# A change to a kernel

A Trainium2 kernel in raw Bass. Each change is traced through the code before it is run; then its result is given, and at the end why.

## The inputs

From the reference program:

~~~python
D_MODEL = 1024
BATCH = 1
SEQ = 256
DEPTH = 2
N_MEM = 256
EPS = 1e-5
N_EVEN = (DEPTH + 1) // 2
N_ODD = DEPTH // 2
SSD_HEADS = 16
SSD_HEAD_DIM = 64
SSD_INNER = SSD_HEADS * SSD_HEAD_DIM
SSD_GROUPS = 2
SSD_STATE = 64
SSD_CONV = 4
SSD_CHUNK = 128
SSD_XBC = SSD_INNER + 2 * SSD_GROUPS * SSD_STATE
GLA_HEADS = 4
GLA_KEY = D_MODEL // 2
GLA_VAL = D_MODEL
GLA_HK = GLA_KEY // GLA_HEADS
GLA_HV = GLA_VAL // GLA_HEADS
GLA_RANK = 16
GLA_TAU = 16.0
GLA_CHUNK = 64
IN_SPLITS = (SSD_INNER, SSD_XBC, SSD_HEADS, GLA_KEY, GLA_KEY, GLA_VAL, GLA_RANK, GLA_VAL)
IN_WIDTH = sum(IN_SPLITS)
MIX_WIDTH = SSD_INNER + GLA_VAL
DIFF_HEADS = 8
DIFF_HEAD_DIM = 64
DIFF_V_DIM = 2 * DIFF_HEAD_DIM
DIFF_QK = DIFF_HEADS * 2 * DIFF_HEAD_DIM
DIFF_QKV = 2 * DIFF_QK + DIFF_HEADS * DIFF_V_DIM
Q_BLOCK = 128
X_HEADS = 4
X_HEAD_DIM = D_MODEL // X_HEADS
D_FF = 4 * D_MODEL
kernel_name = "hybrid_ssd_gla_diffattn_trunk"
~~~

The reference program's inputs, by name, type and shape:

~~~text
x: float32 [1, 256, 1024]
mem: float32 [1, 256, 1024]
ev_norm: float32 [1, 1024]
ev_w_in: float32 [1, 1024, 5408]
ev_conv_w: float32 [1, 4, 1280]
ev_conv_b: float32 [1, 1280]
ev_dt_bias: float32 [1, 16]
ev_a_log: float32 [1, 16]
ev_d_skip: float32 [1, 16]
ev_ssd_norm: float32 [1, 1024]
ev_gla_w2: float32 [1, 16, 512]
ev_gla_b: float32 [1, 512]
ev_gla_norm: float32 [1, 256]
ev_w_out: float32 [1, 2048, 1024]
od_norm: float32 [1, 1024]
od_w_qkv: float32 [1, 1024, 3072]
od_lam_q1: float32 [1, 64]
od_lam_k1: float32 [1, 64]
od_lam_q2: float32 [1, 64]
od_lam_k2: float32 [1, 64]
od_subln: float32 [1, 128]
od_w_o: float32 [1, 1024, 1024]
xa_norm: float32 [2, 1024]
xa_mem_norm: float32 [2, 1024]
xa_wq: float32 [2, 1024, 1024]
xa_wkv: float32 [2, 1024, 2048]
xa_wo: float32 [2, 1024, 1024]
mlp_norm: float32 [2, 1024]
mlp_w1: float32 [2, 1024, 4096]
mlp_w2: float32 [2, 4096, 1024]
final_norm: float32 [1024]
~~~

## The kernel

This version passes the check below. Parts that the changes do not touch are left out, as marked.

~~~python
import math
from contextlib import ExitStack
import concourse.bass as bass
import numpy as np
from concourse import mybir
F32 = mybir.dt.float32
F32R = mybir.dt.float32r
I32 = mybir.dt.int32
ALU = mybir.AluOpType
ACT = mybir.ActivationFunctionType
AX = mybir.AxisListType.X
P = 128
D = 1024
L = 256
NT = L // P
KT = D // P
EPS = 1e-5
FF = 4 * D
PIECES = 4
SH, SP_, SG, SN = 16, 64, 2, 64
XBC = SH * SP_ + 2 * SG * SN
# ... lines 22 to 27 left out
XH, XHD, NM = 4, 256, 256
Z0, XBC0 = 0, 1024
DT0 = XBC0 + XBC
Q0 = DT0 + SH
# ... lines 32 to 37 left out
for _name, _count in [("ev", 8), ("od", 8), ("xa0", 8), ("xa1", 8), ("mem0", 8), ("mem1", 8), ("mlp0", 8),
# ... lines 39 to 43 left out
NROW = 48 + 4 * DHD
C_ID, C_TRI, C_ONE, C_NEG = 0, P, 2 * P, 3 * P
NCONST = 3 * P + 16
LEVELS = [64, 32, 16, 8, 4, 2, 1]
REG = 16672
XB, CV, TT, ZZ, MM, GG, QK, VV = 0, 2592, 5152, 7712, 9760, 11808, 12576, 14624
XBW = L + TAPS - 1
XS, XDT, WX, YC = XB, TT, CV, CV + 1024
CC2, GXA, GXB, STT_, SXT, RR, OO = MM, TT, TT + 1024, CV, CV + 1024, ZZ, XB
MEM, FIN = VV, QK
DQ, DK, DV, BIAS, SC, AN, AT = 0, 2048, 4096, 6144, 8192, 12288, 13312
CQ, CP, CPT = 0, 2048, 4096
ROUNDS = [(1, 2, 0), (0, 4, 0), (1, 2, 4)]
AT_TILE0 = 8
def groups_of(w):
    out = []
# ... lines 60 to 62 left out
    def cross(layer):
        add(f"xk{layer}_", "T", w["xa_wkv"][layer], (0, 512))
        add(f"xv{layer}_", "N", w["xa_wkv"][layer], (1024, 1536))
    def tail(layer):
# ... lines 67 to 69 left out
        add(f"down{layer}_", "N", w["mlp_w2"][layer], (0, 512), range(0, FF, D))
# ... lines 71 to 91 left out
def trunk(nc, w):
    groups = groups_of(w)
    number = {g[0]: n for n, g in enumerate(groups)}
# ... lines 95 to 99 left out
    with ctx:
# ... lines 101 to 128 left out
        def sem(name):
            if name not in sems:
                sems[name] = ctx.enter_context(nc.semaphore(name))
            return sems[name]
        def after(name, n):
            family, base = stage.get(name, (name, 0))
            return sem(family), base + n
        with nc.sbuf_tensor("region", [P, REG], F32) as region:
            pass
        with nc.sbuf_tensor("hid_hi", [P, FF // P, L], F32R) as hid_hi, \
                nc.sbuf_tensor("hid_lo", [P, FF // P, L], F32R) as hid_lo:
# ... lines 140 to 144 left out
        x = sb("x", [P, NT, D])
        a_hi, a_lo = sb("a_hi", [P, KT, L], F32R), sb("a_lo", [P, KT, L], F32R)
        b_hi, b_lo = sb("b_hi", [P, KT, L], F32R), sb("b_lo", [P, KT, L], F32R)
        mem_t = sb("mem_t", [P, KT, NM])
        xk = sb("xk", [P, KT, NM])
        xv = sb("xv", [P, NM // P, D])
# ... lines 151 to 157 left out
        row = sb("row", [P, NROW])
# ... lines 159 to 164 left out
        rbc = {"n0": sb("rbc_x", [P, L]), "mem": sb("rbc_mem", [P, NM])}
        rbc["n1"] = rbc["n0"]
        L_ = [ctx.enter_context(nc.psum_tensor(f"lin{n}", [P, 512], F32)) for n in range(4)]
        X_ = [ctx.enter_context(nc.psum_tensor(f"mix{n}", [P, 512], F32)) for n in range(4)]
        def R(off, *dims):
            return bass.AP(tensor=region, offset=off, ap=[[REG, P], *[list(d) for d in dims]])
        small_at = {}
        def sm(name, n):
            if name not in small_at:
                small_at[name] = (sum(v[1] for v in small_at.values()), n)
            at, n = small_at[name]
            return small[:, at:at + n]
        ident, tri, ones = const[:, C_ID:C_ID + P], const[:, C_TRI:C_TRI + P], const[:, C_ONE:C_ONE + P]
        neghalf = const[:, C_NEG:C_NEG + 16]
        def col(name, k=0):
            return cols[:, COLS[name] + k:COLS[name] + k + 1]
# ... lines 181 to 205 left out
        def evac(g, b):
            return sem(f"evac{g % 2}{b}"), g // 2 + 1
        def tracker(eng, own):
            tally, last = {}, []
            def op(ins, name=None, value=None):
                name = name or own
                tally[name] = tally.get(name, 0) + 1
                s, v = after(name, value or tally[name])
                ins.then_inc(s, 1)
                last[:] = [s, v]
                return ins
            def settle():
                eng.wait_ge(last[0], last[1])
            def link(ins, name=None):
                op(ins, name)
                settle()
            return op, settle, link
        block = ctx.enter_context(nc.Block())
        @block.sync
        def _(e):
            def load(dst, src, name):
                e.dma_start(dst, src).then_inc(sem(name), 16)
            def weights(c):
                width = chunks[c][3]
                for j in range(PIECES):
# ... lines 231 to 233 left out
                    e.dma_start(raw[:, j, :, 0:width], piece_source(c, j)).then_inc(sem(f"raw_ready{j}"), 16)
# ... lines 235 to 240 left out
            load(R(MEM, (D, NT), (1, D)), w["mem"][0].rearrange("(t p) d -> p t d", p=P), "mem_loaded")
            load(row[:], w["row"].to_broadcast([P, NROW]), "row_loaded")
            load(w2g[:], w["gla_w2b"], "w2g_loaded")
            load(mask[:], w["mask"], "mask_loaded")
            for c in range(1, len(chunks)):
                weights(c)
                if c == first_chunk[number["dq0"]] + 1:
                    e.wait_ge(*after("group_done", number["down0_1"] + 1))
                    load(R(BIAS, (1, 2048)), w["bias"], "bias_loaded")
# ... lines 250 to 259 stand in the diff
            def take(b):
                if freed[b]:
                    e.wait_ge(*after(freed[b][0], freed[b][1]))
                return X_[b]
            def product(name, act, ready, per=2, before={}):
                g = number[name]
                _, mode, parts = groups[g]
                bank = banks_of(g)
                hi, lo = act
                if g >= 2:
                    for b in range(2):
                        s, v = evac(g - 2, b)
                        e.wait_ge(s, v)
                for n, (_, _, _, width) in enumerate(parts):
                    c = first_chunk[g] + n
                    for j in range(PIECES):
                        if n == len(parts) - 1 and j in before:
                            before[j]()
                        e.wait_ge(*after(ready, per * (PIECES * n + j + 1)))
                        e.wait_ge(*after("hi_ready", 4 * c + j + 1))
                        e.wait_ge(*after("lo_dve" if j % 2 == 0 else "lo_pool", 2 * c + j // 2 + 1))
                        begin, end = n == 0 and j == 0, n == len(parts) - 1 and j == PIECES - 1
                        if mode == "T":
                            for f in range(width // P):
                                out = bank[f // 2][:, (f % 2) * L:(f % 2 + 1) * L]
                                for kk in range(2):
                                    k = 2 * j + kk
                                    wh, wl = (t[:, j, kk, f * P:(f + 1) * P] for t in (w_hi, w_lo))
                                    e.matmul(out, wh, hi[:, k, :], start=begin and kk == 0 and f % 2 == 0,
                                             stop=False, skip_group_check=True)
                                    e.matmul(out, wh, lo[:, k, :], start=False, stop=False, skip_group_check=True)
                                    m = e.matmul(out, wl, hi[:, k, :], start=False, stop=end and kk == 1,
                                                 skip_group_check=True)
                        else:
                            for kk in range(2):
                                k = KT * n + 2 * j + kk
                                for t in range(NT):
                                    ah, al = (a[:, k, t * P:(t + 1) * P] for a in (hi, lo))
                                    out = bank[t][:, :]
                                    e.matmul(out, ah, w_hi[:, j, kk, :], start=begin and kk == 0, stop=False)
                                    e.matmul(out, ah, w_lo[:, j, kk, :], start=False, stop=False)
                                    m = e.matmul(out, al, w_hi[:, j, kk, :], start=False, stop=end and kk == 1)
                        m.then_inc(sem("group_done" if end else "mm_done"), 1)
            def product_pair(name, act, ready, before=({}, {})):
                g = number[name]
                hi, lo = act
                for n in range(2):
                    for j in range(PIECES):
# ... lines 308 to 326 left out
                        m.then_inc(sem("group_done" if end else "mm_done"), 1)
# ... lines 328 to 336 left out
            def turn_x(key, last, n):
                for t in range(NT):
                    e.wait_ge(*evac(last - 1 + n, t))
                turn(key, lambda t, k: x[:, t, k * P:(k + 1) * P], banks=(2 * n, 2 * n + 1))
# ... lines 341 to 351 left out
            A, B = (a_hi, a_lo), (b_hi, b_lo)
            e.wait_ge(*after("const_loaded", 16))
            e.wait_ge(*after("prow_loaded", 16))
            e.transpose(take(0)[:, 0:NCOLS], prow[:], const[0:NCOLS, 0:NCOLS]).then_inc(sem("cols_T"), 1)
# ... lines 356 to 361 left out
            def dt_and_gate():
# ... lines 363 to 371 left out
                m.then_inc(sem("dg_mm"), 1)
                freed[1] = ("dg_copy", 1)
            def glr_turn():
# ... lines 375 to 378 left out
                m.then_inc(sem("glr_T"), 1)
                freed[1] = ("glrt_ready", 1)
            def gate():
                e.wait_ge(*after("glrt_ready", 1))
                e.wait_ge(*after("w2g_loaded", 16))
                for t in range(NT):
                    e.matmul(take(2 + t)[:, :], glr_t[:, t * P:(t + 1) * P], w2g[:], start=True,
                             stop=True).then_inc(sem("g_mm"), 1)
# ... lines 387 to 390 left out
            def cumulate():
# ... lines 392 to 395 left out
                e.matmul(bank[:, 2 * SH:3 * SH], ones, la[:, 0:SH], start=True, stop=True).then_inc(sem("cum_mm"), 1)
                freed[2] = ("cum_ready", 1)
            def decay_rows(t):
                for b in range(4):
# ... lines 400 to 404 left out
                    m.then_inc(sem("cumb_mm"), 1)
                    freed[b] = ("seg", 4 * t + b + 1)
            def ssd_turn():
                e.wait_ge(*after("conv_silu", 1))
                for b in range(4):
# ... lines 410 to 413 left out
                    m.then_inc(sem("xs_T"), 1)
                    freed[b] = ("xs_ready", b + 1)
            def ssd_scores():
                for g in range(SG):
# ... lines 418 to 421 left out
                    e.matmul(bank[:, L:L + P], bt[lo_:hi_, P:L], ct[lo_:hi_, P:L], start=True,
                             stop=True).then_inc(sem("ssd_score"), 1)
                    freed[g] = ("ssd_g", 3 * (g + 1))
            def ssd_y(t):
                e.wait_ge(*after("ssd_m", 2 * (t + 1)))
                e.wait_ge(*after("xdt", 2))
                for b in range(2):
# ... lines 429 to 433 left out
                    m.then_inc(sem("y_mm"), 1)
                    freed[2 * t + b] = ("y_add", 2 * t + b + 1)
            def ssd_cross():
                e.wait_ge(*after("wx", 1))
                for g in range(SG):
                    e.matmul(take(g)[:, :], R(GG + g * 384 + P, (1, P)), R(WX + g * 512, (1, 512)), start=True,
                             stop=True).then_inc(sem("yc_mm"), 1)
# ... lines 441 to 446 left out
            def gla_cumulate():
                e.wait_ge(*after("sp_ready", 2))
                for b in range(2):
# ... lines 450 to 455 left out
                    m.then_inc(sem("gcum_mm"), 1)
                    freed[2 + b] = ("gcum", b + 1)
            def gla_diagonal():
                for n in ("q0", "k0"):
                    for b in range(2):
                        e.wait_ge(*evac(number[n], b))
                for t in range(NT):
# ... lines 463 to 467 left out
                    m.then_inc(sem("diag_mm"), 1)
                    freed[t] = ("gla_diag", t + 1)
            def level(n):
                buf = GXA if n % 2 == 0 else GXB
                e.wait_ge(*after("gx", n + 1))
                if n == 0:
# ... lines 474 to 477 left out
                    m.then_inc(sem("level_mm"), 1)
                    freed[0] = ("gla_cross", 1)
                    return
                for t in range(NT):
# ... lines 482 to 486 left out
                    m.then_inc(sem("level_mm"), 1)
                    freed[b] = ("gla_s", 2 * (n - 1) + t + 1)
            def turn_y():
                e.wait_ge(*after("yn", 4))
                turn("y", lambda t, k: R(XS + t * D + k * P, (1, P)))
            product("xk0_1", B, "mg0_lo", before={1: lambda: ssd_y(1), 2: ssd_cross, 3: gla_cumulate})
            product("xv0_0", B, "mg0_lo", before={0: gla_diagonal})
            product("xv0_1", B, "mg0_lo", before={0: lambda: level(0), 2: lambda: level(1)})
            product("v0", A, "n0_lo", before={0: lambda: level(2), 2: lambda: level(3)})
            product("v1", A, "n0_lo", before={0: lambda: level(4), 2: lambda: level(5)})
            product("r0", A, "n0_lo", before={0: lambda: level(6), 2: lambda: level(7)})
            product("r1", A, "n0_lo", before={1: turn_y})
            def gla_out():
                for n in ("v0", "v1"):
                    for b in range(2):
                        e.wait_ge(*evac(number[n], b))
                e.wait_ge(*after("gla_s", 14))
                for t in range(NT):
                    for b in range(2):
                        bank = take(2 * t + b)
                        for i in range(2):
                            h = 2 * b + i
                            out = bank[:, i * GV:(i + 1) * GV]
                            m = e.matmul(out, R(STT_ + t * 512 + h * P, (1, P)), R(VV + t * D + h * GV, (1, GV)),
                                         start=True, stop=t == 0)
                            if t == 1:
                                m = e.matmul(out, R(SXT + h * P, (1, P)), R(VV + h * GV, (1, GV)), start=False,
                                             stop=True)
                        m.then_inc(sem("o_mm"), 1)
                        freed[2 * t + b] = ("on", 2 * (2 * t + b + 1))
            def turn_o():
                e.wait_ge(*after("on", 8))
                turn("o", lambda t, k: R(OO + t * D + k * P, (1, P)))
# ... lines 520 to 526 stand in the diff
                        e.wait_ge(*evac(number[f"xq{l}_{hh}"], b))
                    for t in range(NT):
                        bank = take(2 * hh + t)
                        for i in range(2):
                            h = 2 * hh + i
                            for dd in range(2):
                                m = e.matmul(bank[:, i * NM:(i + 1) * NM], R(CQ + (2 * h + dd) * L + t * P, (1, P)),
                                             xk[:, 2 * h + dd, :], start=dd == 0, stop=dd == 1)
# ... lines 535 to 558 left out
                product(f"xq{l}_0", one, f"xn{l}_lo",
                        before={1: lambda: turn_x(f"xn{l}", number["outo1" if l == 0 else "dout1"], 1)})
                product(f"xq{l}_1", one, f"xn{l}_lo", before={1: lambda: scores(0), 3: lambda: p_turn(0)})
                values(0)
                scores(1)
                product_pair(f"xo{l}_0", two, f"c{l}_lo", ({2: lambda: p_turn(1), 3: lambda: values(1)},
                                                          {3: lambda: turn_x(f"mn{l}", number[f"xo{l}_1"], 0)}))
                product(f"up{l}_0", one, f"mn{l}_lo", before={1: lambda: turn_x(f"mn{l}", number[f"xo{l}_1"], 1)})
                for n in range(1, 8):
                    product(f"up{l}_{n}", one, f"mn{l}_lo")
                product(f"down{l}_0", (hid_hi, hid_lo), f"hid{l}", 1)
                product(f"down{l}_1", (hid_hi, hid_lo), f"hid{l}", 1,
                        before={1: lambda: turn_x("n1", number["down0_1"], 0)} if l == 0 else {})
            tail(0, B, A)
            def diff_scores(r):
                t, per, first = ROUNDS[r]
                keys = (t + 1) * P
                for n in (("dq0", "dk0"), ("dq1", "dk1"), ())[r]:
                    for b in range(2):
                        e.wait_ge(*evac(number[n], b))
                for b in range(4):
# ... lines 580 to 586 left out
                    m.then_inc(sem("d_score"), 1)
                    freed[b] = ("d_bias", 4 * r + b + 1)
            def diff_turn(r):
                e.wait_ge(*after("d_an", (4, 12, 16)[r]))
                for b in range(2):
# ... lines 592 to 595 left out
                    m.then_inc(sem("d_anT"), 1)
                    freed[b] = ("d_at", 2 * r + b + 1)
            def diff_out():
                for n in ("dv0", "dv1"):
                    for b in range(2):
                        e.wait_ge(*evac(number[n], b))
                e.wait_ge(*after("d_at", 6))
                for t in range(NT):
                    for b in range(2):
                        bank = take(2 * t + b)
                        for i in range(4):
                            h = 4 * b + i
                            for s in range(t + 1):
                                slot = AT_TILE0 + h if t == 0 else (2 * h + s if h < 4 else 8 + 2 * h + s)
                                m = e.matmul(bank[:, i * P:(i + 1) * P], R(AT + slot * P, (1, P)),
                                             R(DV + s * D + h * P, (1, P)), start=s == 0, stop=s == t)
                        m.then_inc(sem("do_mm"), 1)
                        freed[2 * t + b] = ("d_on", 2 * t + b + 1)
            def turn_d():
                e.wait_ge(*after("d_on", 4))
                turn("d", lambda t, k: R(SC + t * D + k * P, (1, P)))
            product("dq0", A, "n1_lo", before={1: lambda: turn_x("n1", number["down0_1"], 1)})
            product("dk0", A, "n1_lo", before={2: lambda: rows("n1", 2)})
            product("dq1", A, "n1_lo", before={1: lambda: diff_scores(0)})
            product("dk1", A, "n1_lo", before={2: lambda: diff_turn(0)})
            product("dv0", A, "n1_lo", before={1: lambda: diff_scores(1)})
            product("dv1", A, "n1_lo", before={3: lambda: diff_turn(1)})
            product("xk1_0", B, "mg1_lo", before={0: lambda: diff_scores(2)})
            product("xk1_1", B, "mg1_lo", before={1: lambda: diff_turn(2), 2: diff_out})
# ... lines 625 to 631 stand in the diff
            op, settle, link = tracker(e, "act_step")
            def split(c, before={}):
                for j in range(PIECES):
# ... lines 635 to 639 left out
                    e.wait_ge(sem(f"raw_ready{j}"), 16 * (c + 1))
                    if c > 0:
                        piece_free(e, c - 1, j)
                    op(e.activation(w_hi[:, j, :, 0:width], raw[:, j, :, 0:width], ACT.Copy), "hi_ready")
                if PIECES in before:
                    before[PIECES]()
            def ahead(name, before={}):
                g = number[name]
                n = len(groups[g][2])
                for i in range(n):
                    split(first_chunk[g] + i + 1, before if i == n - 1 else {})
                return g
            def done(g):
                e.wait_ge(*after("group_done", g + 1))
            def copy0(name, dst, scale=1.0, before={}):
                g = ahead(name, before)
                done(g)
                s, v = evac(g, 0)
                op(e.activation(dst, bank_view(g, 0, dst), ACT.Copy, scale=scale), s.name, v)
# ... lines 659 to 666 left out
            def hi_parts(key, act, gain, banks=range(4)):
                for b in banks:
                    e.wait_ge(*after(key + "_T", b + 1))
                    for kk in range(2):
                        k = 2 * b + kk
                        op(e.activation(act[:, k, :], X_[b][:, kk * L:(kk + 1) * L], ACT.Copy, scale=gain(k)),
                           key + "_hi")
            def squares_x(key, last, n):
                sumsq(key, [(2 * n + t, x[:, t, n * 512:(n + 1) * 512], evac(last - 1 + n, t)) for t in range(NT)])
# ... lines 676 to 693 left out
            def dg_copy():
                e.wait_ge(*after("dg_mm", 1))
                for t in range(NT):
                    ins = e.activation(dgs[:, t, :], X_[1][:, t * 32:(t + 1) * 32], ACT.Copy,
                                       scale=sm("n0_r", 2)[:, t:t + 1])
# ... lines 699 to 710 left out
            link(e.activation(junk[:], junk[:], ACT.Exp, scale=-1.0))
# ... lines 712 to 716 left out
            def ssd_exp(t):
                e.wait_ge(*after("seg_min", t + 1))
                link(e.activation(R(MM, (1, 2048)), R(MM, (1, 2048)), ACT.Exp), "ssd_exp")
            def tanh_gate(name, n, base, before={}):
                g = ahead(f"{name}{n}", before)
                done(g)
                for t in range(NT):
                    op(e.activation(R(base + t * D + n * 512, (1, 512)), banks_of(g)[t][:, :], ACT.Tanh,
                                    scale=sm("n0_hr", 2)[:, t:t + 1]), name + "_tanh")
            def conv_first(cs):
                for n in ("xbc0", "xbc1"):
                    for b in range(2):
                        e.wait_ge(*evac(number[n], b))
                e.wait_ge(*evac(number["xbc2"], 0))
                e.wait_ge(*after("half", 1))
                for c in cs:
                    op(e.activation(R(CV + c * L, (1, L)), R(XB + c * XBW, (1, L)), ACT.Identity,
                                    bias=half[:, 40 + c:41 + c], scale=half[:, c:c + 1]), "conv_first")
            def mem_copy(bs):
                for b in bs:
                    e.wait_ge(*after("mem_T", b + 1))
                    op(e.activation(mem_t[:, 2 * b:2 * b + 2, :], X_[b][:, :].rearrange("p (a b) -> p a b", a=2),
                                    ACT.Copy), "mem_copy")
            ahead("q0", {0: lambda: conv_first(range(5)), 1: lambda: conv_first(range(5, XT)), 3: decay_factors})
            ahead("k0", {0: lambda: ssd_exp(0), 1: lambda: mem_copy((0, 1)), 3: lambda: mem_copy((2, 3))})
            mem_hi(0)
            def conv_tanh():
                e.wait_ge(*after("conv", 10))
                op(e.activation(R(TT, (1, XT * L)), R(CV, (1, XT * L)), ACT.Tanh), "conv_tanh")
            tanh_gate("z", 0, ZZ, {2: conv_tanh})
            def xs_copy():
                for b in range(4):
# ... lines 749 to 755 stand in the diff
                op(e.activation(R(CC2, (1, 1024)), R(CC2 + 1024, (1, 1024)), ACT.Copy, scale=-1.0), "gneg")
            def gla_exp(n):
                buf = GXA if n % 2 == 0 else GXB
# ... lines 759 to 764 left out
            def y_squares():
                e.wait_ge(*after("yz", 2))
                sumsq("y", [(2 * t + g, R(XS + t * D + g * 512, (1, 512)), None) for t in range(NT) for g in range(SG)])
# ... lines 768 to 772 left out
            copy0("v0", R(VV, (1, 512)), rx[:, 0:1], {1: lambda: gla_exp(4), 3: lambda: gla_exp(5)})
            copy0("v1", R(VV + 512, (1, 512)), rx[:, 0:1], {1: lambda: gla_exp(6), 3: lambda: gla_exp(7)})
            tanh_gate("r", 0, RR)
            tanh_gate("r", 1, RR, {1: lambda: hi_parts("y", b_hi, lambda k: col("ssdn", k))})
# ... lines 777 to 784 left out
            ahead("outy1", {1: lambda: hi_parts("o", a_hi, lambda k: col("glan", k % 2))})
            ahead("outo0")
            def half_ready(key, last, dst, gain):
                def f():
# ... lines 789 to 795 stand in the diff
            def tail(l, one, two):
                rest(f"xn{l}", number["outo1" if l == 0 else "dout1"], one[0], lambda k: col(f"xa{l}", k))
                rs = sm(f"c{l}_sum", 8)
                def exps(hh):
                    for t in range(NT):
                        e.wait_ge(*after(f"c{l}_max", 2 * hh + t + 1))
                        for i in range(2):
                            n = t * XH + 2 * hh + i
                            op(e.activation(R(CP + n * NM, (1, NM)), X_[2 * hh + t][:, i * NM:(i + 1) * NM], ACT.Exp,
                                            bias=sm(f"c{l}_nmax", 8)[:, n:n + 1], scale=sm(f"xn{l}_s", 2)[:, t:t + 1],
                                            accum_out=rs[:, n:n + 1]), f"c{l}_exp")
                def pt_copy(hh):
                    for mt in range(2):
                        e.wait_ge(*after(f"c{l}_pT", 2 * hh + mt + 1))
                        op(e.activation(R(CPT + (mt * XH + 2 * hh) * L, (1, 512)), X_[2 * hh + mt][:, :], ACT.Copy),
                           f"c{l}_pt")
                def o_hi(hh):
                    for h in (2 * hh, 2 * hh + 1):
                        e.wait_ge(*after(f"c{l}_T", h + 1))
                        op(e.activation(two[0][:, 2 * h:2 * h + 2, :], X_[h][:, :].rearrange("p (a b) -> p a b", a=2),
                                        ACT.Copy), f"c{l}_hi")
# ... lines 817 to 821 left out
                ahead(f"xo{l}_1", {3: half_ready(f"mn{l}", number[f"xo{l}_1"], one[0], lambda k: col(f"mlp{l}", k))})
                rest(f"mn{l}", number[f"xo{l}_1"], one[0], lambda k: col(f"mlp{l}", k))
                for n in range(8):
                    g = ahead(f"up{l}_{n}")
                    done(g)
                    for b in range(2):
                        if n > 0:
                            e.wait_ge(*after("hid_sq", 16 * l + 2 * n + b - 1))
                        s, v = evac(g, b)
                        op(e.activation(junk[:, b, :], banks_of(g)[b][:, :], ACT.Relu), s.name, v)
                    for b in range(2):
                        e.wait_ge(*after("hid_sq", 16 * l + 2 * n + b + 1))
                        op(e.activation(hid_hi[:, 4 * n + 2 * b:4 * n + 2 * b + 2, :],
# ... lines 835 to 841 stand in the diff
            rest("n1", number["down0_1"], a_hi, lambda k: col("od", k))
            def lam_exp():
                e.wait_ge(*after("lam_dot", 1))
# ... lines 845 to 855 left out
            def at_copy(r):
                for b in range(2):
                    e.wait_ge(*after("d_anT", 2 * r + b + 1))
                    op(e.activation(R(AT + (2 * r + b) * 512, (1, 512)), X_[b][:, :], ACT.Copy), "d_at")
# ... lines 860 to 871 left out
                        e.wait_ge(*after("do_sum", b - 1))
                    op(e.activation(junk[:, b % 2, :], X_[b][:, :], ACT.Square), "do_sq")
            ahead("xk1_1", {1: lambda: at_copy(2), 2: do_squares})
# ... lines 875 to 883 stand in the diff
            def split(c, before={}):
                for j in range(PIECES):
                    if j in before:
# ... lines 887 to 895 left out
            def ahead(name, before={}):
                g = number[name]
                n = len(groups[g][2])
                for i in range(n):
                    split(first_chunk[g] + i + 1, before if i == n - 1 else {})
                return g
            def done(g):
                e.wait_ge(*after("group_done", g + 1))
            def copy1(name, dst, scale=None, before={}):
                g = ahead(name, before)
                done(g)
                s, v = evac(g, 1)
                src = bank_view(g, 1, dst)
                if scale is None:
                    op(e.tensor_copy(dst, src), s.name, v)
                else:
                    op(e.tensor_scalar(dst, src, scale, None, ALU.mult), s.name, v)
            def by_rows(name, dsts, key, scale=1.0, before={}):
# ... lines 914 to 917 left out
                for b, dst in enumerate(dsts):
                    s, v = evac(g, b)
                    op(e.scalar_tensor_tensor(out=dst, in0=bank_view(g, b, dst), scalar=scale, in1=r, op0=ALU.mult,
                                              op1=ALU.mult), s.name, v)
            def add_x(name, n, scale=None, before={}):
                add_bank(ahead(name, before), n, scale)
            def add_bank(g, n, scale=None):
# ... lines 925 to 933 left out
            def lo_parts(key, act, gain, banks=range(4)):
                for b in banks:
                    e.wait_ge(*after(key + "_hi", 2 * (b + 1)))
                    for kk in range(2):
                        k = 2 * b + kk
                        op(e.scalar_tensor_tensor(out=act[1][:, k, :], in0=X_[b][:, kk * L:(kk + 1) * L],
                                                  scalar=gain(k), in1=act[0][:, k, :].bitcast(F32), op0=ALU.mult,
                                                  op1=ALU.subtract), key + "_lo")
# ... lines 942 to 950 left out
            A, B = (a_hi, a_lo), (b_hi, b_lo)
# ... lines 952 to 1006 left out
            def conv(j):
                settle()
                for c in range(XT):
                    if j == 1:
                        e.wait_ge(*after("conv_first", c + 1))
                    dst = R(CV + c * L, (1, L))
                    op(e.scalar_tensor_tensor(out=dst, in0=R(XB + c * XBW + j, (1, L)), scalar=tap(j, c), in1=dst,
                                              op0=ALU.mult, op1=ALU.add), "conv" if j == TAPS - 1 else None)
            cc = sm("cc", 48)
            def cum_copy():
                e.wait_ge(*after("cum_mm", 1))
                link(e.tensor_copy(cc, X_[2][:, 0:48]), "cum_ready")
                link(e.tensor_tensor(sm("wts", 16), cc[:, 32:48], cc[:, 0:16], ALU.subtract), "cum_ready")
            def heads(ap, n=SP_):
                return ap.unsqueeze(2).to_broadcast([P, ap.shape[1], n])
            def decay(t):
                for b in range(4):
                    e.wait_ge(*after("cumb_mm", 4 * t + b + 1))
                    op(e.tensor_tensor(R(MM + b * 512, (P, 4), (1, P)), X_[b][:, :].rearrange("p (h q) -> p h q", h=4),
                                       heads(cc[:, t * SH + 4 * b:t * SH + 4 * b + 4], P), ALU.subtract), "seg")
                settle()
                link(e.tensor_scalar(R(MM, (1, 2048)), R(MM, (1, 2048)), 0.0, None, ALU.min), "seg_min")
            def weigh(t):
                e.wait_ge(*after("ssd_exp", t + 1))
                for g in range(SG):
                    m = R(MM + g * 1024, (P, 8), (1, P))
                    op(e.tensor_tensor(m, m, R(GG + g * 384 + 2 * P * t, (0, 8), (1, P)), ALU.mult), "ssd_m")
            def soft_gate():
                e.wait_ge(*after("g_ln", 1))
                for t in range(NT):
# ... lines 1037 to 1043 stand in the diff
                g = ahead(f"{name}{n}", before)
                for t in range(NT):
                    e.wait_ge(*after(name + "_tanh", 2 * n + t + 1))
                    s, v = evac(g, t)
                    dst = R(base + t * D + n * 512, (1, 512))
                    op(e.scalar_tensor_tensor(out=dst, in0=dst, scalar=1.0, in1=banks_of(g)[t][:, :], op0=ALU.add,
                                              op1=ALU.mult), s.name, v)
# ... lines 1051 to 1054 left out
            gated("z", 0, ZZ, {1: lambda: mem_lo(0), 3: conv_silu})
            def ssd_g():
                for g in range(SG):
                    e.wait_ge(*after("ssd_score", g + 1))
                    G = GG + g * 384
                    op(e.tensor_tensor(R(G, (1, P)), X_[g][:, 0:P], tri, ALU.mult), "ssd_g")
                    op(e.tensor_copy(R(G + P, (1, P)), X_[g][:, P:2 * P]), "ssd_g")
                    op(e.tensor_tensor(R(G + 2 * P, (1, P)), X_[g][:, 2 * P:3 * P], tri, ALU.mult), "ssd_g")
                settle()
                weigh(0)
            def xdt():
                for t in range(NT):
# ... lines 1067 to 1089 stand in the diff
                    e.wait_ge(*after("yc_mm", g + 1))
                    op(e.tensor_tensor(R(YC + g * 512, (SP_, 8), (1, SP_)),
                                       X_[g][:, :].rearrange("p (h q) -> p h q", h=8),
                                       heads(sm("e1", 16)[:, 8 * g:8 * g + 8]), ALU.mult), "yc_scaled")
                settle()
                link(e.tensor_tensor(R(XS + D, (1, D)), R(XS + D, (1, D)), R(YC, (1, D)), ALU.add))
            def gla_cum():
                for b in range(2):
                    e.wait_ge(*after("gcum_mm", b + 1))
                    op(e.tensor_scalar(R(CC2 + 1024 + b * 512, (1, 512)), X_[2 + b][:, :], -1.0 / TAU, None, ALU.mult),
                       "gcum")
# ... lines 1101 to 1119 left out
            def mult(n):
# ... lines 1121 to 1125 left out
                op(e.tensor_tensor(v, v, R(QK, (2 * b, m), (1024 + b, 2), (1, b)), ALU.mult), "gx")
            def scores(n):
# ... lines 1128 to 1131 left out
                settle()
# ... lines 1133 to 1146 left out
            def yz():
                hr = sm("n0_hr", 2)
                for t in range(NT):
                    y = R(XS + t * D, (1, D))
                    op(e.scalar_tensor_tensor(out=y, in0=y, scalar=hr[:, t:t + 1], in1=R(ZZ + t * D, (1, D)),
                                              op0=ALU.mult, op1=ALU.mult), "yz")
            def yn():
                e.wait_ge(*after("y_rstd", 1))
                for t in range(NT):
                    for g in range(SG):
# ... lines 1157 to 1163 stand in the diff
                  {0: gla_diag, 1: lambda: diff(0), 2: step(0)})
            copy1("xv0_1", xv[:, 1, 512:1024], rm_, {0: step(1), 1: yn, 2: step(2)})
            rx = sm("n0_r", 2)
            copy1("v0", R(VV + D, (1, 512)), rx[:, 1:2], {0: step(3), 2: step(4)})
            copy1("v1", R(VV + D + 512, (1, 512)), rx[:, 1:2], {0: step(5), 2: step(6)})
            gated("r", 0, RR, {0: step(7), 2: step(8)})
            gated("r", 1, RR, {1: lambda: lo_parts("y", B, lambda k: col("ssdn", k))})
            def o_norm():
                e.wait_ge(*after("o_rstd", 1))
                for n in ("r0", "r1"):
                    e.wait_ge(*evac(number[n], 1))
                for b in range(4):
                    for i in range(2):
                        t, h = b // 2, 2 * (b % 2) + i
                        op(e.scalar_tensor_tensor(out=R(OO + t * D + h * GV, (1, GV)),
                                                  in0=X_[b][:, i * GV:(i + 1) * GV],
                                                  scalar=sm("o_r", 8)[:, 2 * b + i:2 * b + i + 1],
                                                  in1=R(RR + t * D + h * GV, (1, GV)), op0=ALU.mult, op1=ALU.mult),
                           "on")
# ... lines 1183 to 1189 stand in the diff
                def maxima(hh):
                    e.wait_ge(*after(f"xn{l}_rstd", 1))
                    for t in range(NT):
# ... lines 1193 to 1197 left out
                def normalise(hh):
                    e.wait_ge(*after(f"c{l}_exp", 4 * (hh + 1)))
                    settle()
# ... lines 1201 to 1208 left out
                def o_lo(hh):
# ... lines 1210 to 1216 left out
                o_lo(0)
                maxima(1)
                normalise(1)
                ahead(f"xo{l}_0", {3: lambda: o_lo(1)})
                add_x(f"xo{l}_1", 1, None, {2: lambda: add_bank(number[f"xo{l}_0"], 0),
                                            4: lambda: lo_parts(f"mn{l}", one, lambda k: col(f"mlp{l}", k), (0, 1))})
                lo_parts(f"mn{l}", one, lambda k: col(f"mlp{l}", k), (2, 3))
                for n in range(8):
                    g = ahead(f"up{l}_{n}")
                    for b in range(2):
                        e.wait_ge(*evac(g, b))
                        settle()
# ... lines 1229 to 1232 left out
                        hi = hid_hi[:, 4 * n + 2 * b:4 * n + 2 * b + 2, :].bitcast(F32)
                        op(e.tensor_tensor(lo, sp[:, b, :].rearrange("p (a c) -> p a c", a=2), hi, ALU.subtract),
                           f"hid{l}")
# ... lines 1236 to 1242 stand in the diff
                lam = row[:, 48:48 + 4 * DHD].rearrange("p (m a d) -> p m a d", m=2, a=2)
                lp = sm("lam_p", 2 * DHD).rearrange("p (m d) -> p m d", m=2)
                link(e.tensor_tensor(lp, lam[:, :, 0, :], lam[:, :, 1, :], ALU.mult))
# ... lines 1246 to 1254 left out
            def diff_bias(r):
# ... lines 1256 to 1266 left out
                settle()
                link(e.tensor_reduce(nm[:, at:at + 4 * per], R(base, (keys, 4 * per), (1, keys)), AX, ALU.max,
                                     negate=True), "d_max")
            def diff_mix(r):
# ... lines 1271 to 1285 left out
                settle()
# ... lines 1287 to 1295 left out
            by_rows("dk0", qk_rows(DK), "n1", 1.0, {2: lam_end, 3: lambda: row_copy("n1", 2)})
            e.wait_ge(*after("bias_loaded", 16))
            copy1("dq1", R(DQ + 6 * L, (L, 2), (1, L)), DHD ** -0.5, {1: lambda: diff_bias(0)})
            by_rows("dk1", qk_rows(DK + 4 * L), "n1", 1.0, {0: lambda: diff_mix(0), 3: lambda: mem_lo(1)})
            copy1("dv0", R(DV + D, (1, 512)), r1[:, 1:2], {1: lambda: diff_bias(1)})
            copy1("dv1", R(DV + D + 512, (1, 512)), r1[:, 1:2], {0: lambda: diff_mix(1)})
            by_rows("xk1_0", (xk[:, 0:2, :], xk[:, 2:4, :]), "mem", 1.0,
# ... lines 1303 to 1308 left out
            def do_norm():
                e.wait_ge(*after("do_rstd", 1))
                for b in range(4):
                    op(e.tensor_tensor(R(SC + b * 512, (P, 4), (1, P)), X_[b][:, :].rearrange("p (h v) -> p h v", h=4),
                                       heads(sm("do_r", 16)[:, 4 * b:4 * b + 4], P), ALU.mult), "d_on")
            by_rows("xk1_1", (xk[:, 4:6, :], xk[:, 6:8, :]), "mem", 1.0, {2: do_sums})
# ... lines 1315 to 1328 stand in the diff
            def split(c, before={}):
                for j in range(PIECES):
                    if j in before:
# ... lines 1332 to 1340 left out
            def ahead(name, before={}):
                g = number[name]
                n = len(groups[g][2])
                for i in range(n):
                    split(first_chunk[g] + i + 1, before if i == n - 1 else {})
# ... lines 1346 to 1350 left out
            def rstd_x(key, post=None):
# ... lines 1352 to 1354 left out
                link(e.tensor_scalar(r, r, 1.0 / D, EPS, ALU.mult, ALU.add))
                last = e.tensor_tensor(r, r, neghalf[:, 0:2], ALU.pow)
# ... lines 1357 to 1367 left out
            for name in ("xbc1", "xbc2", "q0", "k0", "z0", "z1", "xk0_0", "xk0_1"):
# ... lines 1369 to 1407 left out
def kernel(x, mem, ev_norm, ev_w_in, ev_conv_w, ev_conv_b, ev_dt_bias, ev_a_log, ev_d_skip, ev_ssd_norm, ev_gla_w2,
# ... lines 1409 to 1416 left out
    row = np.concatenate([np.asarray(a).reshape(-1) for a in
# ... lines 1418 to 1444 left out
    result = run_bass_kernel_spmd(nc, [given], core_ids=[0])
    return result.results[0]["out"]
~~~

## The check

Each version is built for the chip and then run in the instruction-level simulator with its race detector on. The run must end, and the outputs must be finite and agree with the reference within bounds. A version can fail by a data race, a semaphore race, a deadlock, NaN or inf, wrong values, a read of memory that it has not written, or a refusal by the build. The simulator fills memory that was never written with NaN and refuses most reads of bytes that still belong to an earlier tile.

## Change 1, to the kernel above

~~~diff
--- before.py
+++ after.py
@@ -250,10 +250,13 @@
                 if c == first_chunk[number["up1_2"]]:
                     e.wait_ge(*after("c1_score", 4))
                     load(xk[:, 0:4, :], w["fnorm"].to_broadcast([P, D]).rearrange("p (a b) -> p a b", a=4), "fnorm_loaded")
-            for t in range(NT):
-                e.wait_ge(*after("final", t + 1))
-                e.dma_start(w["out"][0, t * P:(t + 1) * P, :], R(FIN + t * D, (1, D))).then_inc(sem("stored"), 16)
-            e.wait_ge(*after("stored", 16 * NT))
+            for n in range(2):
+                for t in range(NT):
+                    half_ = slice(n * 512, (n + 1) * 512)
+                    e.wait_ge(*after(f"final{t}", n + 1))
+                    e.dma_start(w["out"][0, t * P:(t + 1) * P, half_],
+                                R(FIN + t * D + n * 512, (1, 512))).then_inc(sem("stored"), 16)
+            e.wait_ge(*after("stored", 2 * 16 * NT))
         @block.tensor
         def _(e):
             freed = [None] * 4
@@ -520,7 +523,7 @@
             product("outy0", B, "y_lo", before={0: gla_out})
             product("outy1", B, "y_lo", before={1: turn_o})
             product("outo0", A, "o_lo")
-            product("outo1", A, "o_lo", before={2: lambda: turn_x("xn0", number["outo1"], 0)})
+            product("outo1", A, "o_lo", before={1: lambda: turn_x("xn0", number["outo1"], 0)})
             def tail(l, one, two):
                 def scores(hh):
                     for b in range(2):
@@ -625,7 +628,7 @@
             product("xv1_0", B, "mg1_lo", before={3: turn_d})
             product("xv1_1", B, "mg1_lo")
             product("dout0", A, "d_lo")
-            product("dout1", A, "d_lo", before={2: lambda: turn_x("xn1", number["dout1"], 0)})
+            product("dout1", A, "d_lo", before={1: lambda: turn_x("xn1", number["dout1"], 0)})
             tail(1, B, A)
         @block.scalar
         def _(e):
@@ -749,7 +752,7 @@
                     e.wait_ge(*after("xs_T", b + 1))
                     op(e.activation(R(XS + b * 512, (1, 512)), X_[b][:, :], ACT.Copy), "xs_ready")
             tanh_gate("z", 1, ZZ, {1: xs_copy})
-            ahead("xk0_0", {3: lambda: ssd_exp(1)})
+            ahead("xk0_0", {2: lambda: ssd_exp(1)})
             ahead("xk0_1")
             def neg_cum():
                 e.wait_ge(*after("gcum", 2))
@@ -789,7 +792,7 @@
                     hi_parts(key, dst, gain, (0, 1))
                     squares_x(key, last, 0)
                 return f
-            ahead("outo1", {3: half_ready("xn0", number["outo1"], b_hi, lambda k: col("xa0", k))})
+            ahead("outo1", {1: half_ready("xn0", number["outo1"], b_hi, lambda k: col("xa0", k))})
             def rest(key, last, dst, gain):
                 hi_parts(key, dst, gain, (2, 3))
                 squares_x(key, last, 1)
@@ -835,7 +838,7 @@
                                         sp[:, b, :].rearrange("p (a c) -> p a c", a=2), ACT.Copy), "hid_hi")
                 ahead(f"down{l}_0")
                 if l == 0:
-                    ahead("down0_1", {3: half_ready("n1", number["down0_1"], a_hi, lambda k: col("od", k))})
+                    ahead("down0_1", {1: half_ready("n1", number["down0_1"], a_hi, lambda k: col("od", k))})
                 else:
                     ahead("down1_1", {3: lambda: squares_x("fin", number["down1_1"], 0)})
             tail(0, (b_hi, b_lo), (a_hi, a_lo))
@@ -875,9 +878,14 @@
             copy0("xv1_0", xv[:, 0, 0:512], rm[:, 0:1], {3: lambda: hi_parts("d", a_hi, lambda k: col("subln"))})
             copy0("xv1_1", xv[:, 0, 512:1024], rm[:, 0:1])
             ahead("dout0")
-            ahead("dout1", {3: half_ready("xn1", number["dout1"], b_hi, lambda k: col("xa1", k))})
+            ahead("dout1", {1: half_ready("xn1", number["dout1"], b_hi, lambda k: col("xa1", k))})
             tail(1, (b_hi, b_lo), (a_hi, a_lo))
             squares_x("fin", number["down1_1"], 1)
+            e.wait_ge(*after("fin_rstd", 1))
+            e.wait_ge(*after("fin_gain", 4))
+            for n in range(2):
+                v = R(FIN + D + n * 512, (1, 512))
+                op(e.activation(v, v, ACT.Copy, scale=sm("fin_r", 2)[:, 1:2]), "final1")
         @block.vector
         def _(e):
             op, settle, link = tracker(e, "dve_step")
@@ -1037,7 +1045,7 @@
                     op(e.tensor_tensor(sp[:, t, :], sp[:, t, :], junk[:, t, :], ALU.add), "sp_ready")
             qk_rows = lambda base: (R(base, (L, 2), (1, L)), R(base + 512, (L, 2), (1, L)))
             by_rows("q0", qk_rows(QK + 1024), "n0", GK ** -0.5,
-                    {1: lambda: conv(1), 2: cum_copy, 3: lambda: decay(0)})
+                    {2: lambda: (cum_copy(), conv(1)), 3: lambda: decay(0)})
             by_rows("k0", qk_rows(QK), "n0", 1.0,
                     {0: lambda: conv(2), 1: soft_gate, 3: lambda: (conv(3), row_copy("mem", 0))})
             def gated(name, n, base, before={}):
@@ -1067,23 +1075,24 @@
                     e.wait_ge(*after("xs_ready", 2 * (t + 1)))
                     op(e.tensor_tensor(R(XDT + t * D, (SP_, SH), (1, SP_)), R(XS + t * D, (SP_, SH), (1, SP_)),
                                        heads(dt[:, t * SH:(t + 1) * SH]), ALU.mult), "xdt")
-            gated("z", 1, ZZ, {2: lambda: (xdt(), ssd_g())})
+            def skip():
+                settle()
+                for t in range(NT):
+                    op(e.tensor_tensor(R(XS + t * D, (SP_, SH), (1, SP_)), R(XS + t * D, (SP_, SH), (1, SP_)),
+                                       heads(row[:, 32:48]), ALU.mult))
+                settle()
+            gated("z", 1, ZZ, {2: lambda: (xdt(), skip(), ssd_g())})
             def y_add(t):
                 for b in range(2):
                     e.wait_ge(*after("y_mm", 2 * t + b + 1))
                     y = R(XS + t * D + b * 512, (1, 512))
                     op(e.tensor_tensor(y, y, X_[2 * t + b][:, :], ALU.add), "y_add")
             def wx():
-                settle()
                 e.wait_ge(*after("wts", 1))
                 op(e.tensor_tensor(R(WX, (SP_, SH), (1, SP_)), R(XDT, (SP_, SH), (1, SP_)), heads(sm("wts", 16)),
                                    ALU.mult), "wx")
-                for t in range(NT):
-                    op(e.tensor_tensor(R(XS + t * D, (SP_, SH), (1, SP_)), R(XS + t * D, (SP_, SH), (1, SP_)),
-                                       heads(row[:, 32:48]), ALU.mult))
-                settle()
             by_rows("xk0_0", (xk[:, 0:2, :], xk[:, 2:4, :]), "mem", 1.0,
-                    {0: wx, 1: lambda: (y_add(0), decay(1))})
+                    {0: lambda: y_add(0), 1: lambda: decay(1), 2: wx, 3: lambda: weigh(1)})
             def y_cross():
                 e.wait_ge(*after("e1", 1))
                 for g in range(SG):
@@ -1157,7 +1166,7 @@
                         y = R(XS + t * D + g * 512, (1, 512))
                         op(e.tensor_scalar(y, y, sm("y_r", 4)[:, 2 * t + g:2 * t + g + 1], None, ALU.mult), "yn")
             by_rows("xk0_1", (xk[:, 4:6, :], xk[:, 6:8, :]), "mem", 1.0,
-                    {0: lambda: weigh(1), 1: lambda: y_add(1), 2: y_cross, 3: lambda: (gla_cum(), yz())})
+                    {1: lambda: y_add(1), 2: y_cross, 3: lambda: (gla_cum(), yz())})
             e.wait_ge(*after("mask_loaded", 16))
             rm_ = sm("mem_r", 2)[:, 1:2]
             copy1("xv0_0", xv[:, 1, 0:512], rm_,
@@ -1183,7 +1192,13 @@
             add_x("outy0", 0, None, {3: o_norm})
             add_x("outy1", 1, None, {1: lambda: lo_parts("o", A, lambda k: col("glan", k % 2))})
             add_x("outo0", 0)
-            add_x("outo1", 1, None, {3: lambda: lo_parts("xn0", B, lambda k: col("xa0", k), (0, 1))})
+            add_x("outo1", 1, None, {1: lambda: lo_parts("xn0", B, lambda k: col("xa0", k), (0, 1))})
+            def fin_gain(n):
+                e.wait_ge(*after("fnorm_loaded", 16))
+                for t in range(NT):
+                    e.wait_ge(*evac(number[f"down1_{n}"], t))
+                    op(e.tensor_tensor(R(FIN + t * D + n * 512, (1, 512)), x[:, t, n * 512:(n + 1) * 512],
+                                       xk[:, 2 * n:2 * n + 2, :].rearrange("p a b -> p (a b)"), ALU.mult), "fin_gain")
             def tail(l, one, two):
                 lo_parts(f"xn{l}", one, lambda k: col(f"xa{l}", k), (2, 3))
                 nm, ri = sm(f"c{l}_nmax", 8), sm(f"c{l}_ri", 8)
@@ -1236,7 +1251,8 @@
                 e.wait_ge(*after(f"mn{l}_rstd", 1))
                 add_x(f"down{l}_0", 0, sm(f"mn{l}_s", 2))
                 add_x(f"down{l}_1", 1, sm(f"mn{l}_s", 2),
-                      {3: lambda: lo_parts("n1", A, lambda k: col("od", k), (0, 1))} if l == 0 else {})
+                      {1: lambda: lo_parts("n1", A, lambda k: col("od", k), (0, 1))} if l == 0
+                      else {1: lambda: fin_gain(0)})
             tail(0, B, A)
             lo_parts("n1", A, lambda k: col("od", k), (2, 3))
             def lam_dot():
@@ -1315,14 +1331,14 @@
             copy1("xv1_0", xv[:, 1, 0:512], rm_, {1: do_norm, 3: lambda: lo_parts("d", A, lambda k: col("subln"))})
             copy1("xv1_1", xv[:, 1, 512:1024], rm_)
             add_x("dout0", 0)
-            add_x("dout1", 1, None, {3: lambda: lo_parts("xn1", B, lambda k: col("xa1", k), (0, 1))})
+            add_x("dout1", 1, None, {1: lambda: lo_parts("xn1", B, lambda k: col("xa1", k), (0, 1))})
             tail(1, B, A)
+            fin_gain(1)
             e.wait_ge(*after("fin_rstd", 1))
-            e.wait_ge(*after("fnorm_loaded", 16))
-            for t in range(NT):
-                op(e.scalar_tensor_tensor(out=R(FIN + t * D, (1, D)), in0=x[:, t, :], scalar=sm("fin_r", 2)[:, t:t + 1],
-                                          in1=xk[:, 0:4, :].rearrange("p a b -> p (a b)"), op0=ALU.mult, op1=ALU.mult),
-                   "final")
+            settle()
+            for n in range(2):
+                v = R(FIN + n * 512, (1, 512))
+                op(e.tensor_scalar(v, v, sm("fin_r", 2)[:, 0:1], None, ALU.mult), "final0")
         @block.gpsimd
         def _(e):
             op, settle, link = tracker(e, "pool_step")
~~~

### Trace

1. The diff, in order.
- Sync: `out` leaves in four half-row DMAs, gated by `final0` and `final1`; `stored` total 64.
- PE: `turn_x` for `xn0` and `xn1` moves from slot 2 to slot 1 (X_ banks 0, 1).
- ACT: `ssd_exp(1)` moves from slot 3 to 2; `half_ready` for `xn0`, `n1` and `xn1` from 3 to 1; new `final1` ops on FIN row-tile 1.
- DVE: `conv(1)` follows `cum_copy` at q0 slot 2; new `skip` on XS inside z1; `wx`, `y_add(0)`, `decay(1)` and `weigh(1)` rearranged; `lo_parts` moves to slot 1; new `fin_gain` writes FIN from `x` and `xk`, half 0 at down1_1 slot 1; `final0` scales row-tile 0.

2. Stores. For `n` = 0, 1 and `t` = 0, 1 the waits are `final{t}` >= 1, then 2. `final0` comes from DVE twice and `final1` from ACT twice, each in half order. Four DMAs of 16 make 64 = `2 * 16 * NT`. Each name has one producer engine. The counts agree.

3. Early `turn_x` on outo1. It waits for `evac(last - 1 + n, t)`, here outo0's evacuations, and DVE issues those in `add_x("outo0", 0)` before it starts outo1's slots. Slot 1 on DVE waits for `xn0_hi`, ACT slot 1 waits for `xn0_T`, and PE slot 1 waits only for outo0 and free banks. Does ACT overwrite `b_hi` while it is still an operand? Its last reader is outy1. The transposes come later on PE, and the Trainium skill's tensor page says matmuls start and complete in program order, so `xn0_T` covers those reads. The dout1 case has the same shape, and in down0_1 PE already turned at slot 1. No cycle appears.

4. q0. `cum_copy` ends in `link`, and `conv(1)` begins with `settle()` and waits for `conv_first` c+1. The ACT slots that produce `conv_first` are 0 and 1, so the later DVE slot cannot block them. `decay(0)` follows at slot 3. Closed.

5. `skip`. Could it overwrite XS while `xdt` still reads it? `skip` opens with `settle()`, which waits for `xdt` count 2, and closes with another settle before `ssd_g`. `xdt` itself waits for `xs_ready` 2 and 4, covering all four 512-word copies. `row[:, 32:48]` arrives with one DMA; what orders DVE after `row_loaded` is left out. PE reads XDT, not XS, for `ssd_y`, so early scaling leaves those values alone.

6. xk0_0. Slot 0 `y_add(0)` waits for `y_mm` 1 and 2; `ssd_y(0)` needs `ssd_m` 2 and `xdt` 2, both issued in z1. Slot 1 `decay(1)` overwrites MM only after both `y_mm` counts, so PE has read MM. ACT slot 2 waits for `seg_min` 2 from DVE slot 1, and DVE slot 3 `weigh(1)` waits for `ssd_exp` 2. `wx` at slot 2 still precedes `ssd_cross`, which is in xk0_1 slot 2. Its leading settle was removed, but XDT was settled at the start of `skip`. The placement of the xk0_0 PE product is left out; the printed waits form no loop.

7. `fin_gain` sources. `fnorm_loaded` 16 guards `xk[:, 0:4, :]`, and the `evac` of down1_n guards `x`. Tensor operands are float32 in SBUF, 512 wide on both sides; legal on DVE. The sources are sound.

8. `fin_gain` destination: who else owns FIN's bytes? `FIN = QK = 12576` in `region`. `region` is opened and released at once (`as region: pass`), and the next statement opens `hid_hi` and `hid_lo`, each [P, 32, 256] words. They take 16384 words against REG = 16672. Separate placement would need 66688 + 65536 bytes, beside x, a, b, mem_t, xk and xv at 65536 bytes, before weight buffers; 197760 of about 208 KiB leaves roughly 15 KiB, too little for three 16 KiB weight sets of the shape `[PIECES, 2, 512]`. The layout is therefore a deliberate overlay: `hid_hi` at words 0..8191 and `hid_lo` at 8192..16383.

9. Overlap in numbers. Half 0, t = 0 writes words 12576..13087, which is `hid_lo` k = 17..19. Half 0, t = 1 writes 13600..14111, which is k = 21..23. In `product` mode N, `k = KT * n + 2 * j + kk`: k = 17 is part 2 piece 0, 18 and 19 piece 1, 21 piece 2, 22 and 23 piece 3. `al` from `lo` is read by `e.matmul(out, al, w_hi[:, j, kk, :], ...)` in down1_1 as well as down1_0.

10. What orders those reads before the write? `fin_gain(0)` waits for `fnorm_loaded` and for `evac` of down1_0, both met while down1_1 still runs. `ahead` has four trips; the callback sits in trip 3, whose chunk lies past the last chunk, so no new weight can be split there. Trip 2 splits part 3. ACT waits `piece_free(e, c - 1, j)`, so its hi piece j follows PE's part 2 piece j. DVE owns even pieces (`"lo_dve" if j % 2 == 0 else "lo_pool"`), so its last one is j = 2, needing PE through part 2 piece 2.

11. Does that fence reach piece 3? No. `hi_ready` for j = 2 precedes ACT's wait for piece 3. Thus DVE may write words 13824..14111, `hid_lo` k = 22 and the start of 23, while PE's part 2 piece 3 is unissued or running. The removed `final` loop waited for `fin_rstd`, whose sums need down1_1's own evacuation; the new half 0 has no such wait. Middle lines of DVE's `split` are left out, but the printed ownership of pieces gives no ordering with piece 3.

12. Tail. `fin_gain(1)` follows down1_1's evacuation, so its bytes are free. `final0` has a settle after `fin_rstd`; `final1` waits for `fin_gain` 4 and `fin_rstd` 1. Both close.

13. Weighing: the synchronisation moves through steps 3 to 6 hold. The missing order is FIN half 0 against PE's reads of `hid_lo` in the same bytes, on every run since no wait links them. Forecast: a data race, which might also damage down1_1's sums. The remaining doubt is the unprinted split body and allocation lines.

Verdict before the run: it fails with a data race (chance of passing: 12 in 100).

### Result

The version failed with a data race.

~~~text
RaceCondition: Single-core race (core 0)
WRITE(region) without proper synchronization with prior op READ(hid_lo) which is PE instruction #5459, but this WRITE is only synchronized with PE instructions through #5456.
Prior Instruction I-7559 :  PE Matmult out=[dt.float32@lin0_set:[[512, 128], [1, 512]]] in=[dt.float32r@w_hi_set+3072:[[4096, 128], [1, 512]], dt.float32r@hid_lo_set+5632:[[8192, 128], [1, 128]]] start_tensor_calc=False stop_tensor_calc=False tile_size=(128, 128) tile_position=(0, 0) 
Current Instruction I-10317 : DVE TensorTensor wait:S[evac11]>=29 out=[dt.float32@region_set+13600:[[16672, 128], [1, 512]]] in=[dt.float32@x_set+1024:[[2048, 128], [1, 512]], dt.float32@xk_set:[[2048, 128], [1, 512]]] op=AluOpType.mult  update:S[fin_gain]++1
~~~

## Trying a fix

Steps 10 and 11 found it: `hid_lo_set+5632` is k = 22, PE #5459, read by down1_1 part 2 piece 3; DVE I-10317 writes `region_set+13600`, covered only through #5456. The write needs PE's completion of that piece; `piece_free` likely supplies exactly that.

~~~diff
--- before.py
+++ after.py
@@ -1253,5 +1253,5 @@
                 add_x(f"down{l}_1", 1, sm(f"mn{l}_s", 2),
                       {1: lambda: lo_parts("n1", A, lambda k: col("od", k), (0, 1))} if l == 0
-                      else {1: lambda: fin_gain(0)})
+                      else {1: lambda: (piece_free(e, first_chunk[number["down1_1"]] + 2, 3), fin_gain(0))})
             tail(0, B, A)
             lo_parts("n1", A, lambda k: col("od", k), (2, 3))
~~~

PE completes in order, so part 2 piece 3 covers every `hid_lo` read through k = 23. Part 3 starts at word 14336, above half 0's last word 14111. The callback follows DVE's splits for part 3, so PE needs nothing behind the new wait, and no cycle forms. The doubt is the left-out body of `piece_free` and a later hidden fault in the final scaling; both look unlikely. Chance of passing: 90 in 100.

The patched version passed the check.

The run confirms that the wait on part 2 piece 3 ends the reported race; the patched version was not run on a chip. The patch cures the fault and keeps the change. It orders a little more than the race needs: the t = 0 half row, whose words end in k = 19, now waits through piece 3 as well. The body of `piece_free` is left out, so its meaning was a guess that the pass supports.

## Why change 1 failed

The deciding rule is from the overview page of the Trainium skill: engines run in parallel unless a semaphore stands between them, and unsynchronised access to the same memory is a real hazard. Before the change, FIN was written only after `fin_rstd`, which likely follows `down1_1`'s evacuation (the summing lines are left out). A chip could thus corrupt `down1_1`'s operand (not run).

The trace in hindsight. Steps 9 to 11 decided it and hold: they name both the pair of accesses and the boundary of the fence. The message bears out step 8, where the overlay was inferred from a space sum, and settles the doubt of step 11, where the middle of DVE's `split` is left out. Step 6 rests on the unprinted place of the `xk0_0` product and step 5 on an unprinted `row_loaded` wait; the patched version keeps those edits and passes, which settles them for the simulator only. No second fault showed.

To carry over. When a final write moves ahead of the last product's evacuation, map its destination words onto every buffer overlaid there, and check that some wait covers the last matmul reading those words, not merely the previous group's evacuation.
